# Two modulated mixer blocks followed by two attention and MLP blocks

A Trainium2 kernel in Tile, and a series of changes to it. Each change is traced through the code, then its result is given.

The kernel runs `block1` twice, which mixes sliding-window attention, a gated spatial unit and gated linear attention under a modulation vector, and then `block2` twice, which holds attention and a squared-ReLU MLP. Weights arrive by DMA, are split into high and low parts by the scalar and vector engines, and are multiplied on the tensor engine into PSUM banks of the pools `mm`, `aux` and `fin`. Activations live in tagged rings such as `act`, `pr`, `s` and `y`, where a new tile waits until an earlier tile of its tag has had its last access. The modulation products are computed by generators that `pump` advances between matmul groups, with closures in `late` that add up their partial sums. The framework derives all semaphores from reads and writes in program order.

## The inputs

The reference program's inputs, by name, type and shape:

~~~text
x: float32 [1, 256, 2048]
c: float32 [1, 2048]
positions: int32 [1, 256]
w_mod: float32 [2, 2048, 6144]
b_mod: float32 [2, 6144]
g_pre: float32 [2, 2048]
g_post: float32 [2, 2048]
w_in: float32 [2, 2048, 5648]
w_out: float32 [2, 2048, 2048]
swa_sinks: float32 [2, 16]
sg_w: float32 [2, 8, 128, 128]
sg_b: float32 [2, 8, 128]
sg_ln_g: float32 [2, 512]
sg_ln_b: float32 [2, 512]
gla_w_gate_up: float32 [2, 16, 256]
gla_b_gate: float32 [2, 256]
gla_norm_g: float32 [2, 128]
attn_norm_2: float32 [2, 2048]
w_in_2: float32 [2, 2048, 3648]
q_a_norm_2: float32 [2, 384]
kv_a_norm_2: float32 [2, 128]
w_uq_2: float32 [2, 384, 1536]
w_ukv_2: float32 [2, 128, 2048]
lambda_q1_2: float32 [2, 64]
lambda_k1_2: float32 [2, 64]
lambda_q2_2: float32 [2, 64]
lambda_k2_2: float32 [2, 64]
diff_subln_2: float32 [2, 128]
rel_bias_2: float32 [2, 4, 320]
w_o_2: float32 [2, 2048, 2048]
mlp_norm_2: float32 [2, 2048]
w_up_2: float32 [2, 2048, 8192]
w_down_2: float32 [2, 8192, 2048]
final_norm_2: float32 [2048]
~~~

## The kernel

This version passes the check below. Parts that the changes do not touch are left out, as marked.

~~~python
import itertools
import math
from contextlib import ExitStack
import numpy as np
import concourse.bass as bass
import concourse.tile as tile
from concourse import mybir
from concourse._compat import with_exitstack
F32 = mybir.dt.float32
F32R = mybir.dt.float32r
I32 = mybir.dt.int32
U32 = mybir.dt.uint32
AF = mybir.ActivationFunctionType
ALU = mybir.AluOpType
AX = mybir.AxisListType
PSUM = bass.MemoryType.PSUM
ADD, SUB, MUL, MAX, MIN = ALU.add, ALU.subtract, ALU.mult, ALU.max, ALU.min
P = 128
S = 256
D = 2048
KT = D // P
DEPTH = 2
N1 = DEPTH
N2 = DEPTH
EPS = 1e-6
NEG = -1e30
DFF = 4 * D
C_ID, C_REV, C_ONE = 0, 128, 256
C_INV = 384
C_MISC = C_INV + 8
C_SWA = C_MISC + 8
C_CS = C_SWA + 256
C_LEV = C_CS + 128
C_CUM = C_LEV + 6 * 128
C_TAIL = C_CUM + 128
C_GM = C_TAIL + 128
C_MASK = C_GM + 7 * 128
C_MREV = C_MASK + 256
C_ALIBI = C_MREV + 256
C_END = C_ALIBI + 1024
# ... lines 41 to 81 left out
def kernel_body(
    ctx: ExitStack, tc: tile.TileContext,
    x, c, positions, w_mod, b_mod, g_pre, g_post, w_in, w_out, swa_sinks, sg_w, sg_b, sg_ln_g,
    sg_ln_b, gla_w_gate_up, gla_b_gate, gla_norm_g, attn_norm_2, w_in_2, q_a_norm_2,
    kv_a_norm_2, w_uq_2, w_ukv_2, lambda_q1_2, lambda_k1_2, lambda_q2_2, lambda_k2_2,
    diff_subln_2, rel_rev_2, w_o_2, mlp_norm_2, w_up_2, w_down_2, final_norm_2, cst, out,
):
    nc = tc.nc
    V, A, PE, G = nc.vector, nc.scalar, nc.tensor, nc.gpsimd
    const = ctx.enter_context(tc.tile_pool(name="const", bufs=1))
    wp = ctx.enter_context(tc.tile_pool(name="wp", bufs=3))
    ring = ctx.enter_context(tc.tile_pool(name="ring", bufs=1))
    half = ctx.enter_context(tc.tile_pool(name="half", bufs=5))
    gacc = ctx.enter_context(tc.tile_pool(name="gacc", bufs=1))
    dr = ctx.enter_context(tc.tile_pool(name="dr", bufs=1, space=bass.MemoryType.DRAM))
    sm = ctx.enter_context(tc.tile_pool(name="sm", bufs=36))
    mm = ctx.enter_context(tc.tile_pool(name="mm", bufs=3, space=PSUM))
    aux = ctx.enter_context(tc.tile_pool(name="aux", bufs=4, space=PSUM))
    fin = ctx.enter_context(tc.tile_pool(name="fin", bufs=1, space=PSUM))
    uid = itertools.count()
    BUFS = {"act": 42, "pr": 6, "s": 4, "pT": 3, "y": 4, "k": 6}
    def tm(tag, shape=(P, 512), dt=F32):
        return ring.tile(list(shape), dt, tag=tag, bufs=BUFS[tag], name=f"{tag}{next(uid)}")
    def act_tile():
        return tm("act", (P, 2, S), F32R)
    def small(n=16):
        return sm.tile([P, 16], F32, tag="s", name=f"s{next(uid)}")[:, :n]
    def half_tile():
        return half.tile([P, S], F32, tag="h", name=f"h{next(uid)}")
    def gate_load(t, on):
        V.tensor_copy(out=t[0:1, 0:1], in_=on)
    def bank(pool=None, shape=(P, 512)):
        pool = pool or aux
        return pool.tile(list(shape), F32, tag="b", name=f"b{next(uid)}")
    C_RES = C_SWA
    cs = const.tile([P, C_RES], F32, name="cs")
    nc.sync.dma_start(out=cs, in_=cst[:, :C_RES])
    ident = cs[:, C_ID:C_ID + P]
    rev = cs[:, C_REV:C_REV + P]
    ones = cs[:, C_ONE:C_ONE + P]
    neghalf = cs[:, C_MISC:C_MISC + 1]
    junk = const.tile([P, 512], mybir.dt.bfloat16, name="junk")
    X = [[None] * 4 for _ in range(2)]
    def x_load(src, on=None):
        for n in range(4):
            for t in range(2):
                X[t][n] = tm("act")
                if on is not None:
                    gate_load(X[t][n], on)
                nc.sync.dma_start(out=X[t][n], in_=src[t * P:(t + 1) * P, n * 512:(n + 1) * 512])
    fm = const.tile([P, 3 * P], F32, name="fm")
    fmap = {}
    def fm_load(g, parts, on=None):
        st = tm("y")
        if on is not None:
            gate_load(st, on)
        n = 0
# ... lines 139 to 147 left out
    def both(name, ap):
        return [(name, l) for l in range(DEPTH)], ap.rearrange("l (r p) -> (l r) p", p=P)
    fm_load(0, [(["c"], c.rearrange("l (r p) -> (l r) p", p=P))])
    def fill_fm(on):
        fm_load(1, [both("bmod", b_mod), both("gpre", g_pre)], on)
        fm_load(2, [both("gpost", g_post), both("an", attn_norm_2), both("mn", mlp_norm_2), both("qn", q_a_norm_2),
                    both("kvn", kv_a_norm_2)], on)
    def fv(name, k0=0, n=1):
        o = fmap[name] + k0
        return fm[:, o:o + n]
    sc = const.tile([P, KT], F32, name="sc")
    A.activation(out=sc, in_=fv("c", 0, KT), func=AF.Silu)
    sink_bc = const.tile([P, DEPTH, 16], F32, name="sink_bc")
    def gain_row(ap):
        o = const.tile([P, P], F32, tag="gain", name=f"gain{next(uid)}")
        nc.sync.dma_start(out=o, in_=ap.partition_broadcast(P))
        return o
    sgb = const.tile([P, DEPTH, 8], F32, name="sgb")
    def fill_vectors():
        nc.gpsimd.dma_start(out=sink_bc, in_=swa_sinks.partition_broadcast(P))
        for l in range(DEPTH):
            st = tm("y")
            nc.gpsimd.dma_start(out=st[:8, :P], in_=sg_b[l])
            pb = bank()
            PE.transpose(pb[:, :8], st[:8, :P], ident[:8, :8])
            V.tensor_copy(out=sgb[:, l, :], in_=pb[:, :8])
    lam_init = [0.8 - 0.6 * math.exp(-0.3 * l) for l in range(DEPTH)]
    neglam = const.tile([P, DEPTH], F32, name="neglam")
# ... lines 176 to 190 left out
    def copy(eng, out, in_):
        if eng is A:
            A.copy(out=out, in_=in_)
        else:
            V.tensor_copy(out=out, in_=in_)
    def rstd(ss, n, width):
        a = small(width)
        V.tensor_scalar(out=a, in0=ss, scalar1=1.0 / n, scalar2=EPS, op0=MUL, op1=ADD)
        r = small(width)
        G.tensor_tensor(out=r, in0=a, in1=neghalf.to_broadcast([P, width]), op=ALU.pow)
        return r
    def put(dst, ps, scale=None):
        hi, lo = dst[:, 0, :], dst[:, 1, :]
        if scale is None:
            A.copy(out=hi, in_=ps)
            V.tensor_tensor(out=lo, in0=ps, in1=hi.bitcast(F32), op=SUB)
        else:
            A.activation(out=hi, in_=ps, func=AF.Copy, scale=scale)
            V.scalar_tensor_tensor(out=lo, in0=ps, scalar=scale, in1=hi.bitcast(F32), op0=MUL, op1=SUB)
    def put_sb(dst, full):
        hi, lo = dst[:, 0, :], dst[:, 1, :]
        A.copy(out=hi, in_=full)
        V.tensor_tensor(out=lo, in0=full, in1=hi.bitcast(F32), op=SUB)
    def raw_tile(tag="raw"):
        return wp.tile([P, 1024], F32, tag=tag, bufs={"raw": 5, "rawm": 2}[tag], name=f"{tag}{next(uid)}")
    def split(src, n):
        hi = wp.tile([P, 1024], F32R, tag="hi", name=f"hi{next(uid)}")
        lo = wp.tile([P, 1024], F32R, tag="lo", name=f"lo{next(uid)}")
        A.copy(out=hi[:, :n], in_=src)
        V.tensor_tensor(out=lo[:, :n], in0=src, in1=hi[:, :n].bitcast(F32), op=SUB)
        return hi, lo
    def w_unit(w, k0, n0, n, whole=()):
        for k in range(k0, k0 + 4, 2):
            raw = raw_tile()
            nc.sync.dma_start(
                out=raw[:, :2 * n].rearrange("p (k n) -> p k n", k=2),
                in_=w[k * P:(k + 2) * P, n0:n0 + n].rearrange("(k p) n -> p k n", p=P))
            js = [j for j in range(2) if k + j not in whole]
            parts = [(raw[:, j * n:(j + 1) * n], None) for j in range(2)]
            if js:
                o = js[0] * n
                hi, lo = split(raw[:, o:o + len(js) * n], len(js) * n)
                for i, j in enumerate(js):
                    parts[j] = hi[:, i * n:(i + 1) * n], lo[:, i * n:(i + 1) * n]
            yield (k, parts)
    def three(ps, xa, xb, wh, wl, first, last):
        PE.matmul(ps, lhsT=xa, rhs=wh, start=first, stop=False)
        PE.matmul(ps, lhsT=xa, rhs=wl, start=False, stop=False)
        PE.matmul(ps, lhsT=xb, rhs=wh, start=False, stop=last)
    late = []
    def settle():
        while late:
            late.pop()()
    bg = {"work": iter(()), "rate": 0.0, "due": 0.0}
    def background(gens, rate):
        bg.update(work=itertools.chain(*gens), rate=rate, due=0.0)
    def pump():
        settle()
        bg["due"] += bg["rate"]
        while bg["due"] >= 1.0:
            bg["due"] -= 1.0
            next(bg["work"], None)
    def drain():
        for _ in bg["work"]:
            pass
        settle()
    def gemm_chunk(w, xT, units, n0, n, after_unit=None, whole=()):
        ps = [bank(mm) for _ in range(2)]
        for k0 in units:
            for kk, pairs in w_unit(w, k0, n0, n, whole):
                for j, (wh, wl) in enumerate(pairs):
                    for t in range(2):
                        a = xT[kk + j]
                        if wl is None:
                            PE.matmul(ps[t][:, :n], lhsT=a[:, t * P:(t + 1) * P], rhs=wh, start=kk + j == units[0],
                                      stop=kk + j == units[-1] + 3)
                            continue
                        three(ps[t][:, :n], a[:, 0, t * P:(t + 1) * P], a[:, 1, t * P:(t + 1) * P],
                              wh, wl, kk + j == units[0], kk + j == units[-1] + 3)
            if after_unit:
                after_unit()
        return [p[:, :n] for p in ps]
    def gemm(w, xT, units, chunks, evict, after_unit=None):
        for ci, (n0, n) in enumerate(chunks):
            ps = gemm_chunk(w, xT, units, n0, n, after_unit)
            for t in range(2):
                evict(ci, t, ps[t])
    def softmax(ps, nh, nk, bias, scale, sink=None, rd=None):
        w = nk if sink is None else nk + 1
        s = tm("s", (P, 516))[:, :nh * w].rearrange("p (h k) -> p h k", h=nh)
        if sink is not None:
            V.tensor_copy(out=s[:, :, nk:], in_=sink.unsqueeze(2))
        for sl, ap in bias:
# ... lines 284 to 294 left out
    def turn(srcs, eng, m=None, tag="k"):
        pb = bank()
        for j, a in enumerate(srcs):
            if m is None:
                PE.transpose(pb[:, j * P:(j + 1) * P], a, ident)
            else:
                PE.matmul(pb[:, j * P:(j + 1) * P], lhsT=a, rhs=m, start=True, stop=True)
        o = tm(tag)
        copy(eng, o[:, :len(srcs) * P], pb[:, :len(srcs) * P])
        return o
    def y_turn(dst, ytm):
        for jj in range(0, 4, 2):
            pb = bank(shape=(P, 2, S))
            for j in range(2):
                for t in range(2):
                    PE.transpose(pb[:, j, t * P:(t + 1) * P], ytm[t][:, (jj + j) * P:(jj + j + 1) * P], ident)
            for j in range(2):
                put(dst[jj + j], pb[:, j, :])
    ssx = {}
    def x_done(t, n):
        if n == 0:
            ssx[t] = small(4)
        j = junk
        A.activation(out=j, in_=X[t][n], func=AF.Square, accum_out=ssx[t][:, n:n + 1])
    def x_rstd(t):
        a = small(1)
        V.tensor_reduce(out=a, in_=ssx[t], axis=AX.X, op=ADD)
        return rstd(a, D, 1)
    rope = const.tile([P, 2, 2, 16], F32, name="rope")
    def pieces(v):
        o, rest = [], v
        for _ in range(2):
            e = math.floor(math.log2(rest))
            q = math.floor(rest / 2.0 ** (e - 11)) * 2.0 ** (e - 11)
            o.append(q)
            rest -= q
        return o + [float(np.float32(rest))]
    magic = 1.5 * 2.0 ** 23
    def nearest(src, period):
        k = small(16)
        V.tensor_scalar(out=k, in0=src, scalar1=1.0 / period, scalar2=magic, op0=MUL, op1=ADD)
        V.tensor_scalar(out=k, in0=k, scalar1=-magic, scalar2=None, op0=ADD)
        return k
    def take(src, k, piece):
        V.scalar_tensor_tensor(out=src, in0=k, scalar=-piece, in1=src, op0=MUL, op1=ADD)
# ... lines 340 to 378 left out
    def rotate(buf, nh, cos2, sin2, hf):
        m1 = half_tile() if nh * 2 * hf <= S else tm("s")
        m2 = half_tile() if nh * 2 * hf <= S else tm("y")
        a = m1[:, :nh * 2 * hf].rearrange("p (h d) -> p h d", h=nh)
        b = m2[:, :nh * 2 * hf].rearrange("p (h d) -> p h d", h=nh)
        V.tensor_tensor(out=a, in0=buf, in1=cos2.unsqueeze(1).to_broadcast([P, nh, 2 * hf]), op=MUL)
        V.tensor_tensor(out=b[:, :, :hf], in0=buf[:, :, hf:],
                        in1=sin2[:, :hf].unsqueeze(1).to_broadcast([P, nh, hf]), op=MUL)
        V.tensor_tensor(out=b[:, :, hf:], in0=buf[:, :, :hf],
                        in1=sin2[:, hf:].unsqueeze(1).to_broadcast([P, nh, hf]), op=MUL)
        V.tensor_tensor(out=buf, in0=a, in1=b, op=ADD)
    mod = {}
    def gemv(l, part, k0, nk, eng, tag, into=None):
        if (l, part) not in mod:
            mod[l, part] = const.tile([P, KT], F32, name=f"mod{l}_{part}")
        n = nk * P
        per = 1024 // n
        n0 = part * D + k0 * P
        acc = gacc.tile([P, 1024], F32, tag="gacc", name=f"gacc{next(uid)}")[:, :n]
        for u in range(0, KT, per):
            raw = raw_tile(tag)
            nc.sync.dma_start(
                out=raw.rearrange("p (k n) -> p k n", k=per),
                in_=w_mod[l, u * P:(u + per) * P, n0:n0 + n].rearrange("(k p) n -> p k n", p=P))
            for k in range(per):
                w = raw[:, k * n:(k + 1) * n]
                if u + k == 0:
                    eng.tensor_scalar(out=acc, in0=w, scalar1=sc[:, 0:1], scalar2=None, op0=MUL)
                else:
                    eng.scalar_tensor_tensor(out=acc, in0=w, scalar=sc[:, u + k:u + k + 1], in1=acc, op0=MUL, op1=ADD)
            if u + per == KT:
                def finish():
                    pb = bank(fin) if into is None else into
                    for i in range(nk):
                        PE.matmul(pb[:, i:i + 1], lhsT=acc[:, i * P:(i + 1) * P], rhs=ones[:, 0:1],
                                  start=True, stop=True)
                    if into is None:
                        mod_done(l, part, k0, nk, pb)
                late.append(finish)
            yield
        settle()
    def mod_done(l, part, k0, nk, pb):
        o = mod[l, part][:, k0:k0 + nk]
        V.tensor_tensor(out=o, in0=pb[:, :nk], in1=fv(("bmod", l), part * KT + k0, nk), op=ADD)
        if part == 1:
            V.scalar_tensor_tensor(out=o, in0=o, scalar=1.0, in1=fv(("gpre", l), k0, nk), op0=ADD, op1=MUL)
        elif part == 2:
            V.tensor_tensor(out=o, in0=o, in1=fv(("gpost", l), k0, nk), op=MUL)
    def gemv_pe(l, part, k0, nk, tag, pb):
        for i in range(nk):
            n0 = part * D + (k0 + i) * P
            for u in range(0, KT, 8):
                raw = raw_tile(tag)
                nc.sync.dma_start(
                    out=raw.rearrange("p (k n) -> p k n", k=8),
                    in_=w_mod[l, u * P:(u + 8) * P, n0:n0 + P].rearrange("(k p) n -> p k n", p=P))
                for k in range(8):
                    PE.matmul(pb[:, i:i + 1], lhsT=raw[:, k * P:(k + 1) * P], rhs=sc[:, u + k:u + k + 1],
                              start=(u + k == 0), stop=(u + k == KT - 1))
                yield
    def swa(l, q, kv, zs, yT):
        kb = bank(shape=(P, 2, S))
        for j in range(2):
            for t in range(2):
                PE.transpose(kb[:, j, t * P:(t + 1) * P], kv[t][:, j * P:(j + 1) * P], ident)
        kT = tm("k", (P, 2, S))
        copy(A, kT, kb)
# ... lines 446 to 480 left out
    def gla(l, qk, vg, cg, zs, yT):
# ... lines 482 to 487 left out
        gate_up = half.tile([17, S], F32, tag="h", name=f"gate_up{l}")
# ... lines 489 to 515 left out
        def decay(lv):
            eb = bank()
            for t in range(2):
                for hp in range(2):
                    PE.matmul(eb[:, blocks[2 * t + hp]], lhsT=la[:, t, hp * P:(hp + 1) * P],
                              rhs=gc[lv // 4][:, (lv % 4) * P:(lv % 4 + 1) * P], start=True, stop=True)
            e = tm("s", (P, 516))[:, :512]
            A.activation(out=e, in_=eb, func=AF.Exp)
            return e
# ... lines 525 to 558 left out
        for c_ in range(3):
            t, ci = divmod(c_, 2)
            r = slice(ci * 64, (ci + 1) * 64)
            new = half.tile([P, 2, P], F32, tag="st", bufs=3, name=f"st{next(uid)}")
# ... lines 563 to 609 left out
    def sgate(l, u, v, wT, zs, yT):
        lg, lb = tm("k"), tm("k")
        for a in (lg, lb):
            gate_load(a, v[1][0:1, 0:1])
        nc.sync.dma_start(out=lg, in_=sg_ln_g[l].partition_broadcast(P))
        nc.sync.dma_start(out=lb, in_=sg_ln_b[l].partition_broadcast(P))
        ys = []
        for t in range(2):
            st = small(6)
            V.bn_stats(out=st, in_=v[t])
            mv = small(2)
            V.bn_aggr(out=mv, in_=st)
            r = rstd(mv[:, 1:2], 1, 1)
            V.tensor_scalar(out=v[t], in0=v[t], scalar1=mv[:, 0:1], scalar2=r, op0=SUB, op1=MUL)
            V.tensor_tensor(out=v[t], in0=v[t], in1=lg, op=MUL)
            V.tensor_tensor(out=v[t], in0=v[t], in1=lb, op=ADD)
            V.tensor_tensor(out=u[t], in0=u[t], in1=zs[t][2], op=MUL)
            ob = bank()
            for g in range(8):
                PE.matmul(ob[:, g * 64:(g + 1) * 64], lhsT=wT[g // 4][:, (g % 4) * P:(g % 4 + 1) * P],
                          rhs=v[t][:, g * 64:(g + 1) * 64], start=True, stop=True)
            y = tm("y")
            V.tensor_tensor(out=y.rearrange("p (h d) -> p h d", h=8), in0=ob.rearrange("p (h d) -> p h d", h=8),
                            in1=sgb[:, l, :].unsqueeze(2).to_broadcast([P, 8, 64]), op=ADD)
            V.tensor_tensor(out=y, in0=y, in1=u[t], op=MUL)
            ys.append(y)
        y_turn([yT[8 + j] for j in range(4)], ys)
    CH1 = {"q0": (0, 512), "q1": (512, 512), "kv": (1024, 512), "su": (1536, 512), "sv": (2048, 512),
           "qk": (2560, 512), "v0": (3072, 264), "v1": (3336, 264)}
    CH1.update({f"z{j}": (3600 + 512 * j, 512) for j in range(4)})
    def make_hT(l, n, rb, hT, whole):
        for jj in range(0, 4, 2):
            pb = bank(aux if jj else mm, shape=(P, 2, S))
            for j in range(2):
                for t in range(2):
                    PE.transpose(pb[:, j, t * P:(t + 1) * P], X[t][n][:, (jj + j) * P:(jj + j + 1) * P], ident)
            for j in range(2):
                kt = 4 * n + jj + j
                f = half_tile()
                V.scalar_tensor_tensor(out=f, in0=pb[:, j, :], scalar=mod[l, 1][:, kt:kt + 1], in1=rb, op0=MUL, op1=MUL)
                sh = mod[l, 0][:, kt:kt + 1]
                if kt in whole:
                    hT[kt] = tm("act")[:, :S]
                    A.activation(out=hT[kt], in_=f, func=AF.Identity, bias=sh)
                    continue
                hT[kt] = act_tile()
                hi, lo = hT[kt][:, 0, :], hT[kt][:, 1, :]
                A.activation(out=hi, in_=f, func=AF.Identity, bias=sh)
                V.scalar_tensor_tensor(out=lo, in0=f, scalar=sh, in1=hi.bitcast(F32), op0=ADD, op1=SUB)
    def block1(l, phases, split_k, order, prepare, need_gate, whole=()):
        r = [x_rstd(t) for t in range(2)]
        pb = bank()
        for t in range(2):
            dg = half_tile()
            A.activation(out=dg[:, :P], in_=ident, func=AF.Copy, scale=r[t])
            PE.matmul(pb[:, t * P:(t + 1) * P], lhsT=ones, rhs=dg[:, :P], start=True, stop=True)
        rb = const.tile([P, S], F32, tag="rb", name=f"rb{l}")
        V.tensor_copy(out=rb, in_=pb[:, :S])
        hT, yT, val = {}, {}, {}
        def ytiles(k0, n):
            for k in range(k0, k0 + n):
                yT[k] = act_tile()
        def home(name, t):
            if (name, t) not in val:
                val[name, t] = small(16) if name == "cg" else tm("pr" if name == "kv" else "act")
            return val[name, t]
        def places(name, t, ps):
            if name == "v0":
                return [("v", home("v", t)[:, :264], ps)]
            if name == "v1":
                return [("v", home("v", t)[:, 264:], ps[:, :248]), ("cg", home("cg", t), ps[:, 248:])]
            return [(name, home(name, t), ps)]
        def finish(name, t, src):
            if name in ("q0", "q1"):
                o = val[name, t] = tm("pr")
                for g in range(2):
                    A.copy(out=o.rearrange("p (r g d) -> p g r d", r=4, g=2)[:, g],
# ... lines 687 to 689 left out
            for nm, o, a in places(name, t, src):
                if src is val.get((name, t)):
                    a = o
                if name[0] == "z":
                    A.activation(out=o, in_=a, func=AF.Silu)
                elif name[0] == "s":
                    A.activation(out=o, in_=a, func=AF.Gelu_apprx_tanh)
                elif a is not o:
                    A.copy(out=o, in_=a)
                if name == "kv":
                    rotate(o[:, :256].rearrange("p (h d) -> p h d", h=4)[:, :, :16], 4,
                           rope[:, t, 0, :], rope[:, t, 1, :], 8)
        def project(name, units, first, last):
            ps = gemm_chunk(w_in[l], hT, units, *CH1[name], pump, whole)
            for t in range(2):
                if first and last:
                    finish(name, t, ps[t])
                    continue
                for nm, o, a in places(name, t, ps[t]):
                    if first:
                        A.copy(out=o, in_=a)
                    else:
                        V.tensor_tensor(out=o, in0=a, in1=o, op=ADD)
                if last and name[0] != "v":
                    finish(name, t, val[name, t])
        wT = []
        def get(name):
            return [val[name, t] for t in range(2)]
        def mix(name):
            zs = [[val.get((f"z{j}", t)) for j in range(4)] for t in range(2)]
            if name == "SWA":
                ytiles(0, 8)
                swa(l, [get("q0"), get("q1")], get("kv"), zs, yT)
            elif name == "GLA":
                ytiles(12, 4)
                gla(l, get("qk"), get("v"), get("cg"), zs, yT)
            else:
                for i in range(2):
                    wr = tm("s", (P, 4, P))
                    gate_load(wr[:, 0, :], val["z1", 1][0:1, 0:1])
                    nc.sync.dma_start(out=wr, in_=sg_w[l, 4 * i:4 * i + 4].rearrange("g t s -> t g s"))
                    G.affine_select(out=wr, in_=wr, pattern=[[0, 4], [-1, P]], compare_op=ALU.is_ge, fill=0.0,
                                    base=0, channel_multiplier=1)
                    wT.append(turn([wr[:, j, :] for j in range(4)], A))
                ytiles(8, 4)
                sgate(l, get("su"), get("sv"), wT, zs, yT)
        for p, units in enumerate(phases):
            prepare(p)
            for k0 in units:
                make_hT(l, k0 // 4, rb, hT, whole)
            end = p == len(phases) - 1
            for name in order:
                if name in CH1:
                    if split_k is None or name in split_k:
                        project(name, units, p == 0, end)
                    elif end:
                        project(name, sum(phases, ()), True, True)
                elif end:
                    mix(name)
        ggb = []
        def gate_rows():
            gg = mod[l, 2]
            for n in range(4):
                ggb.append(tm("act"))
                pb = bank()
                for j in range(4):
                    dg = half_tile()
                    A.activation(out=dg[:, :P], in_=ident, func=AF.Copy, scale=gg[:, 4 * n + j:4 * n + j + 1])
                    PE.matmul(pb[:, j * P:(j + 1) * P], lhsT=ones, rhs=dg[:, :P], start=True, stop=True)
                A.copy(out=ggb[n], in_=pb)
        outs = [[None] * 4 for _ in range(2)]
        sso = [small(4) for _ in range(2)]
        def ev_half(ci, t, ps):
            o = tm("act")
            outs[t][ci] = o
            A.copy(out=o, in_=ps)
        def ev_o(ci, t, ps):
            o = outs[t][ci]
            V.tensor_tensor(out=o, in0=ps, in1=o, op=ADD)
            A.activation(out=junk, in_=o, func=AF.Square, accum_out=sso[t][:, ci:ci + 1])
            V.tensor_tensor(out=o, in0=o, in1=ggb[ci], op=MUL)
        chunks = [(512 * j, 512) for j in range(4)]
        gemm(w_out[l], yT, (0, 4, 8), chunks, ev_half, pump)
        x_load(x[0] if l == 0 else spill, val["v", 1][0:1, 0:1])
        need_gate()
        gate_rows()
# ... lines 776 to 778 left out
        for t in range(2):
            a = small(1)
            V.tensor_reduce(out=a, in_=sso[t], axis=AX.X, op=ADD)
            ro.append(rstd(a, D, 1))
        for n in range(4):
            for t in range(2):
                V.scalar_tensor_tensor(out=X[t][n], in0=outs[t][n], scalar=ro[t], in1=X[t][n], op0=MUL, op1=ADD)
                x_done(t, n)
                if l + 1 < N1:
                    nc.sync.dma_start(out=spill[t * P:(t + 1) * P, n * 512:(n + 1) * 512], in_=X[t][n])
    def x_turn(n, gname, dst):
        for jj in range(0, 4, 2):
            pb = bank(shape=(P, 2, S))
            for j in range(2):
                kt = 4 * n + jj + j
                for t in range(2):
                    PE.transpose(pb[:, j, t * P:(t + 1) * P], X[t][n][:, (jj + j) * P:(jj + j + 1) * P], ident)
            for j in range(2):
                kt = 4 * n + jj + j
                dst[kt] = act_tile()
                put(dst[kt], pb[:, j, :], scale=fv(gname, kt))
    def attend(nheads, score, bias, scale, vals, dst, m=None):
        for h0 in range(0, nheads, 4):
            pts = {}
            for t, hs in ((0, range(h0, h0 + 4)), (1, range(h0, h0 + 2)), (1, range(h0 + 2, h0 + 4))):
                nk = P * (t + 1)
                nh = len(hs)
                sb = bank()
                for i, h in enumerate(hs):
                    score(t, h, sb[:, i * nk:(i + 1) * nk], nk)
                e, rd = softmax(sb[:, :nh * nk].rearrange("p (h k) -> p h k", h=nh), nh, nk, bias(t, hs[0], nh), scale)
                V.tensor_tensor(out=e, in0=e, in1=rd.unsqueeze(2).to_broadcast([P, nh, nk]), op=MUL)
                pT = turn([e[:, i, b * P:(b + 1) * P] for i in range(nh) for b in range(t + 1)], A, m, tag="pT")
                for i, h in enumerate(hs):
                    for b in range(t + 1):
                        o = (i * (t + 1) + b) * P
                        pts[t, h, b] = pT[:, o:o + P]
            for h in range(h0, h0 + 4, 2):
                ob = bank(shape=(P, 2, S))
                for i in range(2):
                    for t in range(2):
                        for b in range(t + 1):
                            PE.matmul(ob[:, i, t * P:(t + 1) * P], lhsT=vals(b, h + i), rhs=pts[t, h + i, b],
                                      start=(b == 0), stop=(b == t))
                for i in range(2):
                    dst[h + i] = act_tile()
                    put(dst[h + i], ob[:, i, :])
    gains, last = [], [[], []]
    def block2(l, xT, r):
        units = (0, 4, 8, 12)
        mix = {}
        p0 = [[None, None], [None, None]]
        def ev_p0(ci, t, ps):
            o = tm("k")
            p0[t][ci] = o
            A.activation(out=o[:, :288], in_=ps, func=AF.Copy, scale=r[t])
        gemm(w_in_2[l], xT, units, [(0, 288), (288, 288)], ev_p0)
        pr = [[None] * 3 for _ in range(2)]
        def ev_p(ci, t, ps):
            pr[t][ci] = tm("pr")
            A.activation(out=pr[t][ci], in_=ps, func=AF.Copy, scale=r[t])
        gemm(w_in_2[l], xT, units, [(576, 512)], ev_p)
        rope2 = [small2(t) for t in range(2)]
        kr2 = []
        cqn, ckn = [], []
        for t in range(2):
            a, b = p0[t]
            j = junk
            ss = small(3)
            A.activation(out=j[:, :288], in_=a[:, :288], func=AF.Square, accum_out=ss[:, 0:1])
            A.activation(out=j[:, :96], in_=b[:, :96], func=AF.Square, accum_out=ss[:, 1:2])
            A.activation(out=j[:, :P], in_=b[:, 96:224], func=AF.Square, accum_out=ss[:, 2:3])
            V.tensor_tensor(out=ss[:, 0:1], in0=ss[:, 0:1], in1=ss[:, 1:2], op=ADD)
            rq = rstd(ss[:, 0:1], 384, 1)
# ... lines 853 to 856 left out
            V.tensor_scalar(out=n[:, 384:512], in0=b[:, 96:224], scalar1=rk, scalar2=None, op0=MUL)
            cqn.append(n)
            rotate(b[:, 224:288].unsqueeze(1), 1, rope2[t][:, :64], rope2[t][:, 64:], 32)
            k2 = half_tile()
# ... lines 861 to 930 left out
        def score_a(t, h, o, nk):
            PE.matmul(o, lhsT=qn[h][:, t * P:(t + 1) * P], rhs=kn[h][:, :nk], start=True, stop=False)
            PE.matmul(o, lhsT=qrT[t][:, (h // 2) * P:(h // 2 + 1) * P], rhs=krz[:, h % 2, :nk],
                      start=False, stop=True)
        def bias_a(t, h, nh):
            nk = P * (t + 1)
            return [(slice(0, nh), msk[:, S - nk:S].unsqueeze(1).to_broadcast([P, nh, nk]))]
# ... lines 938 to 999 left out
        def score_c(t, h, o, nk):
            for b in range(t + 1):
                PE.matmul(o[:, b * P:(b + 1) * P], lhsT=qT[t][:, h * P:(h + 1) * P], rhs=kT[b][:, h * P:(h + 1) * P],
                          start=True, stop=True)
        def bias_c(t, h, nh):
            i = 0 if t == 0 else 1 + h // 2
            return [(slice(0, nh), rb[i].rearrange("p (h k) -> p h k", h=nh))]
# ... lines 1007 to 1011 left out
        def ev_o(ci, t, ps):
            xc = X[t][ci]
            V.tensor_tensor(out=xc, in0=ps, in1=xc, op=ADD)
            x_done(t, ci)
            if t == 1:
                x_turn(ci, ("mn", l), mT)
        gemm(w_o_2[l], mix, units, [(512 * j, 512) for j in range(4)], ev_o)
        r2 = []
        for t in range(2):
            a = x_rstd(t)
            b = small(1)
            V.tensor_tensor(out=b, in0=a, in1=a, op=MUL)
            r2.append(b)
        hT = {}
        nT = {}
        def up(qd):
            for g in range(2):
                ps = [bank(aux if g % 2 else mm if f < 3 else fin) for f in range(4)]
                for u in range(4):
                    for kk, pairs in w_unit(w_up_2[l], 4 * u, qd * 1024 + g * 512, 512):
                        for f in range(4):
                            for j, (wh, wl) in enumerate(pairs):
                                a = mT[kk + j]
                                PE.matmul(ps[f], lhsT=wh[:, f * P:(f + 1) * P], rhs=a.rearrange("p a b -> p (a b)"),
                                          start=(kk + j == 0), stop=False)
                                PE.matmul(ps[f][:, S:], lhsT=wl[:, f * P:(f + 1) * P], rhs=a[:, 0, :],
                                          start=False, stop=(kk + j == KT - 1))
                for f in range(4):
                    b = half_tile()
                    A.copy(out=b, in_=ps[f][:, S:])
                    s = half_tile()
                    V.tensor_tensor(out=s, in0=ps[f][:, :S], in1=b, op=ADD)
                    s2 = half_tile()
                    V.scalar_tensor_tensor(out=s2, in0=s, scalar=0.0, in1=s, op0=MAX, op1=MUL)
                    k = qd * 8 + g * 4 + f
                    hT[k] = act_tile()
                    put_sb(hT[k], s2)
        def down(qd):
            def ev(ci, t, ps):
                xc = X[t][ci]
                V.scalar_tensor_tensor(out=xc, in0=ps, scalar=r2[t], in1=xc, op0=MUL, op1=ADD)
                if qd == 7:
                    x_done(t, ci)
                    if l + 1 == N2:
                        last[t].append(tm("s", (P, 516))[:, :512] if t else tm("pr"))
                        if ci < 3:
                            V.tensor_tensor(out=last[t][ci], in0=xc, in1=gains[ci], op=MUL)
                    elif t == 1:
                        x_turn(ci, ("an", l + 1), nT)
            gemm(w_down_2[l], hT, tuple(range(qd * 8, qd * 8 + 8, 4)), [(512 * j, 512) for j in range(4)], ev)
        if l + 1 == N2:
            for n in range(4):
                gains.append(tm("y"))
                gate_load(gains[n], r2[1][0:1, :])
                nc.sync.dma_start(out=gains[n], in_=final_norm_2[n * 512:(n + 1) * 512].partition_broadcast(P))
        up(0)
        for qd in range(1, 8):
            up(qd)
            down(qd - 1)
        down(7)
        return nT
    def small2(t):
        o = rope2_t[t]
        return o
    rope2_c = const.tile([P, 2, 128], F32, name="rope2")
    rope2_t = [rope2_c[:, t, :] for t in range(2)]
    def fill_rope2():
        rp = tm("y")
        nc.gpsimd.dma_start(out=rp[:, :128], in_=cst[:, C_CS:C_CS + 128])
        for t in range(2):
            co, si = rp[:, 64 * t:64 * t + 32], rp[:, 64 * t + 32:64 * t + 64]
            V.tensor_copy(out=rope2_t[t][:, 0:32], in_=co)
            V.tensor_copy(out=rope2_t[t][:, 32:64], in_=co)
            V.tensor_scalar(out=rope2_t[t][:, 64:96], in0=si, scalar1=-1.0, scalar2=None, op0=MUL)
            V.tensor_copy(out=rope2_t[t][:, 96:128], in_=si)
    spill = dr.tile([S, D], F32, name="spill")
    def mods(l, part, *ranges, eng=V, tag="rawm"):
        return [gemv(l, part, k0, nk, eng, tag) for k0, nk in ranges]
    def run(gens):
        for g in gens:
            for _ in g:
                pass
    ORDER = ["q0", "q1", "kv", "z0", "z1", "SWA", "su", "sv", "z2", "SG", "qk", "v0", "v1", "z3", "GLA"]
    def prepare0(p):
        drain()
        if p == 0:
            background(mods(0, 1, (4, 4)) + mods(0, 0, (4, 4)), 16 / UN0)
        elif p == 1:
            fill_rope()
            fill_vectors()
            background(mods(0, 1, (8, 4)) + mods(0, 0, (8, 4)), 16 / UN0)
        elif p == 2:
            background(mods(0, 1, (12, 4)) + mods(0, 0, (12, 4)), 16 / UN0)
        else:
            background(mods(0, 2, (0, 8), (8, 8)) + mods(1, 1, (0, 8)) + mods(1, 0, (0, 8)), 64 / RATE0)
    def prepare1(p):
        drain()
        if p == 0:
            background(mods(1, 1, (8, 8)) + mods(1, 0, (8, 8)), 32 / UN1)
        else:
            background(mods(1, 2, (0, 8), (8, 8)), 32 / RATE1)
    UN0 = 9
    UN1 = 24
    RATE1 = 44
    NPE = 2
    RATE0 = 30
    SPLIT0 = ("q0", "q1", "kv", "z0", "z1", "su", "sv", "z2", "qk", "v0", "v1")
    WHOLE0 = (3, 7, 11, 15)
    pb = bank()
    scale, shift = mods(0, 1, (0, 4), tag="raw")[0], gemv_pe(0, 0, 0, NPE, "raw", pb)
    for i in range(4):
        next(scale)
        next(shift, None)
    fill_fm(None)
    run([scale])
    x_load(x[0])
    for n in range(4):
# ... lines 1129 to 1132 left out
    mask1 = const.tile([P, 512], F32, tag="mask", name="mask1")[:, :S]
# ... lines 1134 to 1139 left out
    if N2:
        fill_lambda()
        fill_rope2()
        msk = const.tile([P, 512], F32, tag="mask", name="msk")
        nc.sync.dma_start(out=msk, in_=cst[:, C_MASK:C_MASK + 512])
        xT = {}
        for n in range(4):
            x_turn(n, ("an", 0), xT)
        for l in range(N2):
            r = [x_rstd(t) for t in range(2)]
            xT = block2(l, xT, r)
        r = [x_rstd(t) for t in range(2)]
        for t in range(2):
            for n in range(4):
                o = last[t][n]
                if n < 2:
                    A.activation(out=o, in_=o, func=AF.Copy, scale=r[t])
                elif n == 2:
                    V.tensor_scalar(out=o, in0=o, scalar1=r[t], scalar2=None, op0=MUL)
                else:
                    V.scalar_tensor_tensor(out=o, in0=X[t][n], scalar=r[t], in1=gains[n], op0=MUL, op1=MUL)
                nc.sync.dma_start(out=out[0, t * P:(t + 1) * P, n * 512:(n + 1) * 512], in_=o)
    else:
        for t in range(2):
            for n in range(4):
                nc.sync.dma_start(out=out[0, t * P:(t + 1) * P, n * 512:(n + 1) * 512], in_=X[t][n])
_INS = ['x', 'c', 'positions', 'w_mod', 'b_mod', 'g_pre', 'g_post', 'w_in', 'w_out', 'swa_sinks', 'sg_w', 'sg_b',
        'sg_ln_g', 'sg_ln_b', 'gla_w_gate_up', 'gla_b_gate', 'gla_norm_g', 'attn_norm_2', 'w_in_2', 'q_a_norm_2',
        'kv_a_norm_2', 'w_uq_2', 'w_ukv_2', 'lambda_q1_2', 'lambda_k1_2', 'lambda_q2_2', 'lambda_k2_2',
        'diff_subln_2', 'rel_bias_2', 'w_o_2', 'mlp_norm_2', 'w_up_2', 'w_down_2', 'final_norm_2']
_OUTS = [((1, S, D), 'float32')]
def _layout(name, a):
    if name == 'rel_bias_2':
        a = np.concatenate([a[..., ::-1], np.repeat(a[..., :1], 64, axis=-1)], axis=-1)
    return np.ascontiguousarray(a)
def kernel(**inputs):
# ... lines 1176 to 1180 left out
    for name, a in named:
        arrays[f"in_{name}_dram"] = a
        args.append(nc.dram_tensor(f"in_{name}_dram", a.shape, mybir.dt.from_np(a.dtype), kind="ExternalInput").ap())
    for i, (shape, dtype) in enumerate(_OUTS):
        dt = mybir.dt.from_np(np.dtype(dtype))
        args.append(nc.dram_tensor(f"out_{i}_dram", shape, dt, kind="ExternalOutput").ap())
# ... lines 1187 to 1191 left out
~~~

## The check

Each version is built for the chip and then run in the instruction-level simulator with its race detector on. The run must end, and the outputs must be finite and agree with the reference within bounds. A version can fail by a data race (a PSUM bank conflict among them), a semaphore race, a deadlock, NaN or inf, wrong values, a read of memory that it has not written, or a refusal by the build. The simulator fills memory that was never written with NaN and refuses most reads of bytes that still belong to an earlier tile. Tile gives a tile its slot at its first write; tiles of one tag take their slots in the order in which the code first writes them, while other ready work may be reordered; a deadlock over slots is found when the kernel is built.

## Change 1, to the kernel above

~~~diff
--- before.py
+++ after.py
@@ -1152,12 +1152,10 @@
         for t in range(2):
             for n in range(4):
                 o = last[t][n]
-                if n < 2:
+                if n % 2:
                     A.activation(out=o, in_=o, func=AF.Copy, scale=r[t])
-                elif n == 2:
+                else:
                     V.tensor_scalar(out=o, in0=o, scalar1=r[t], scalar2=None, op0=MUL)
-                else:
-                    V.scalar_tensor_tensor(out=o, in0=X[t][n], scalar=r[t], in1=gains[n], op0=MUL, op1=MUL)
                 nc.sync.dma_start(out=out[0, t * P:(t + 1) * P, n * 512:(n + 1) * 512], in_=o)
     else:
         for t in range(2):
~~~

The final loop now scales each tile of `last` in place by `r[t]`, alternating the scalar and vector engines by parity of `n`, and drops the separate expression for `n == 3`. Two things are to be checked: whether `last[t][n]` is written in `block2` for every `n` that the loop reads, and whether every output column block carries both its factor from `gains` and one factor `r[t]`.

`last[t].append(tm("s", (P, 516))[:, :512] if t else tm("pr"))` runs for all four values of `ci`. The write into it, `V.tensor_tensor(out=last[t][ci], in0=xc, in1=gains[ci], op=MUL)`, stands under `if ci < 3:`. So `last[t][0]` to `last[t][2]` hold data, and `last[t][3]` has no slot when `block2` returns.

The loop meets that tile first at `t` = 0, `n` = 3. Since 3 % 2 is 1, `A.activation(out=o, in_=o, func=AF.Copy, scale=r[t])` runs, and it is both the first write and the first read of this `pr` tile. Its input is one of the six `pr` slots, whose bytes still belong to an earlier `pr` tile, so the read is refused. A chip would scale and store those stale bytes.

Blocks 0 to 2 carry `gains[n]` and one `r[t]`. Block 3 carries neither `X[t][3]` nor `gains[3]`, because the dropped branch supplied both. That second fault would show only when outputs are compared, after the refused read.

Verdict: it reads memory that it has not written, or goes out of bounds.

Result: the version read memory that it had not written, or went out of bounds.

~~~text
RuntimeError: Attempt to read data for sbuf tensor pr5488_25825 (id: 4673) accessed memory that's potentially conflicting with
  - pr4119_18913 (line 104, id: 3462)
~~~

## Change 2, to the kernel above

~~~diff
--- before.py
+++ after.py
@@ -1053,9 +1053,8 @@
                 if qd == 7:
                     x_done(t, ci)
                     if l + 1 == N2:
-                        last[t].append(tm("s", (P, 516))[:, :512] if t else tm("pr"))
-                        if ci < 3:
-                            V.tensor_tensor(out=last[t][ci], in0=xc, in1=gains[ci], op=MUL)
+                        last[t].append(tm("s"  if t else "pr", (P, 516) if t else (P, 512))[:, :512])
+                        V.tensor_tensor(out=last[t][ci], in0=xc, in1=gains[ci], op=MUL)
                     elif t == 1:
                         x_turn(ci, ("an", l + 1), nT)
             gemm(w_down_2[l], hT, tuple(range(qd * 8, qd * 8 + 8, 4)), [(512 * j, 512) for j in range(4)], ev)
@@ -1152,12 +1151,10 @@
         for t in range(2):
             for n in range(4):
                 o = last[t][n]
-                if n < 2:
+                if n % 2:
                     A.activation(out=o, in_=o, func=AF.Copy, scale=r[t])
-                elif n == 2:
+                else:
                     V.tensor_scalar(out=o, in0=o, scalar1=r[t], scalar2=None, op0=MUL)
-                else:
-                    V.scalar_tensor_tensor(out=o, in0=X[t][n], scalar=r[t], in1=gains[n], op0=MUL, op1=MUL)
                 nc.sync.dma_start(out=out[0, t * P:(t + 1) * P, n * 512:(n + 1) * 512], in_=o)
     else:
         for t in range(2):
~~~

In the last `down`, `last[t][ci]` now receives the product with `gains[ci]` for all four chunks, and the final loop scales every tile in place by `r[t]`, alternating engines. Two things are to be checked: whether all four `last[t]` tiles are fully written before the scaling reads them, and whether the `pr` and `s` slots they take are released by earlier tiles in time.

For `qd == 7` and `l + 1 == N2`, `ev` appends a tile and at once issues `V.tensor_tensor(out=last[t][ci], in0=xc, in1=gains[ci], op=MUL)` for `ci` 0 to 3. Output, `xc` and `gains[ci]` are all 128 by 512, so each of the eight tiles is written whole. The scaling loop comes later in program order and reads the same tiles, so each read waits for its product. `r[t]` comes from the four columns of `ssx[t]`, which `x_done` fills from the unscaled `xc`. Every block therefore carries its gain once and `r[t]` once, and the in-place scaling is elementwise on either engine.

`last[0]` needs four of the six `pr` slots and `last[1]` all four `s` slots. The printed code from `gemm(w_o_2[l], mix, ...)` to the end of `block2` uses, apart from `last`, `act`, `h`, `y`, weight and PSUM tiles and those of the pools `sm` and `const`; its input is `mix`, already in `act` tiles. The earlier `pr` and `s` tiles thus have their last reads ahead of the final `down` and free their slots. Eight new tiles take eight slots, and none must wait for another of them.

Verdict: it passes the check.

Result: the version passed the check.

## Change 3, on top of change 2

~~~diff
--- before.py
+++ after.py
@@ -1148,13 +1148,12 @@
             r = [x_rstd(t) for t in range(2)]
             xT = block2(l, xT, r)
         r = [x_rstd(t) for t in range(2)]
-        for t in range(2):
-            for n in range(4):
-                o = last[t][n]
-                if n % 2:
-                    A.activation(out=o, in_=o, func=AF.Copy, scale=r[t])
-                else:
-                    V.tensor_scalar(out=o, in0=o, scalar1=r[t], scalar2=None, op0=MUL)
+        for n in range(4):
+            fb = tm("y")
+            nc.sync.dma_start(out=fb, in_=final_norm_2[n * 512:(n + 1) * 512].partition_broadcast(P))
+            for t in range(2):
+                o = tm("s")
+                V.scalar_tensor_tensor(out=o, in0=X[t][n], scalar=r[t], in1=fb, op0=MUL, op1=MUL)
                 nc.sync.dma_start(out=out[0, t * P:(t + 1) * P, n * 512:(n + 1) * 512], in_=o)
     else:
         for t in range(2):
~~~

The final loop now reloads each block of `final_norm_2` into a `y` tile and computes the output from `X`, `r[t]` and `fb` into fresh `s` tiles, leaving `last` unread. Two things are to be checked: whether the `s` and `y` slots of `last[1]` and `gains` are released for `o` and `fb`, and whether `X[t][n]` still holds the final unscaled residual when it is read.

`last[1][n]` now has one accessor, the product in `ev`, so its `s` slot is released when that write is done. The loop then makes eight `o` tiles in four `s` slots. Each `o` has one writer and one store, and the fifth takes its slot after the store of an earlier one, which needs nothing from later tiles. The `y` slots are held by the four `gains`, each read by two products, for `t` = 0 and `t` = 1. Once both are done a slot passes to an `fb`, so four `fb` tiles follow four `gains`. The DMA writes all 128 by 512 values of `fb`, and both multiplies wait for it.

`X[t][n]` is last written by `V.scalar_tensor_tensor(out=xc, in0=ps, scalar=r2[t], in1=xc, op0=MUL, op1=ADD)` at `qd` = 7. `x_done` reads it and writes `junk`, and the product writes `last`, so the residual stays unscaled. The new expression multiplies it by `r[t]` and by `fb` once each, into a separate tile, which gives residual times norm times gain for every block.

Verdict: it passes the check.

Result: the version passed the check.

## Change 4, to the kernel above

This one passes the check and is taken as given; later changes start from it.

~~~diff
--- before.py
+++ after.py
@@ -92,14 +92,14 @@
     wp = ctx.enter_context(tc.tile_pool(name="wp", bufs=3))
     ring = ctx.enter_context(tc.tile_pool(name="ring", bufs=1))
     half = ctx.enter_context(tc.tile_pool(name="half", bufs=5))
-    gacc = ctx.enter_context(tc.tile_pool(name="gacc", bufs=1))
+    gacc = ctx.enter_context(tc.tile_pool(name="gacc", bufs=2))
     dr = ctx.enter_context(tc.tile_pool(name="dr", bufs=1, space=bass.MemoryType.DRAM))
     sm = ctx.enter_context(tc.tile_pool(name="sm", bufs=36))
     mm = ctx.enter_context(tc.tile_pool(name="mm", bufs=3, space=PSUM))
     aux = ctx.enter_context(tc.tile_pool(name="aux", bufs=4, space=PSUM))
     fin = ctx.enter_context(tc.tile_pool(name="fin", bufs=1, space=PSUM))
     uid = itertools.count()
-    BUFS = {"act": 42, "pr": 6, "s": 4, "pT": 3, "y": 4, "k": 6}
+    BUFS = {"act": 38, "pr": 6, "s": 4, "pT": 3, "y": 4, "k": 6}
     def tm(tag, shape=(P, 512), dt=F32):
         return ring.tile(list(shape), dt, tag=tag, bufs=BUFS[tag], name=f"{tag}{next(uid)}")
     def act_tile():
@@ -238,14 +238,16 @@
         PE.matmul(ps, lhsT=xa, rhs=wl, start=False, stop=False)
         PE.matmul(ps, lhsT=xb, rhs=wh, start=False, stop=last)
     late = []
-    def settle():
-        while late:
-            late.pop()()
-    bg = {"work": iter(()), "rate": 0.0, "due": 0.0}
+    AGE = 2
+    def settle(age=0):
+        while late and bg["n"] - late[0][0] >= age:
+            late.pop(0)[1]()
+    bg = {"work": iter(()), "rate": 0.0, "due": 0.0, "n": 0}
     def background(gens, rate):
         bg.update(work=itertools.chain(*gens), rate=rate, due=0.0)
     def pump():
-        settle()
+        bg["n"] += 1
+        settle(AGE)
         bg["due"] += bg["rate"]
         while bg["due"] >= 1.0:
             bg["due"] -= 1.0
@@ -414,9 +416,8 @@
                                   start=True, stop=True)
                     if into is None:
                         mod_done(l, part, k0, nk, pb)
-                late.append(finish)
+                late.append((bg["n"], finish))
             yield
-        settle()
     def mod_done(l, part, k0, nk, pb):
         o = mod[l, part][:, k0:k0 + nk]
         V.tensor_tensor(out=o, in0=pb[:, :nk], in1=fv(("bmod", l), part * KT + k0, nk), op=ADD)
@@ -733,19 +734,23 @@
                     wT.append(turn([wr[:, j, :] for j in range(4)], A))
                 ytiles(8, 4)
                 sgate(l, get("su"), get("sv"), wT, zs, yT)
+        def enter(p):
+            prepare(p)
+            for k0 in phases[p]:
+                make_hT(l, k0 // 4, rb, hT, whole)
+        enter(0)
         for p, units in enumerate(phases):
-            prepare(p)
-            for k0 in units:
-                make_hT(l, k0 // 4, rb, hT, whole)
             end = p == len(phases) - 1
-            for name in order:
-                if name in CH1:
-                    if split_k is None or name in split_k:
-                        project(name, units, p == 0, end)
-                    elif end:
-                        project(name, sum(phases, ()), True, True)
-                elif end:
+            now = [n for n in order if end or n in CH1 and (split_k is None or n in split_k)]
+            for i, name in enumerate(now):
+                if not end and i == len(now) - AHEAD:
+                    enter(p + 1)
+                if name not in CH1:
                     mix(name)
+                elif split_k is None or name in split_k:
+                    project(name, units, p == 0, end)
+                else:
+                    project(name, sum(phases, ()), True, True)
         ggb = []
         def gate_rows():
             gg = mod[l, 2]
@@ -1091,6 +1096,7 @@
         for g in gens:
             for _ in g:
                 pass
+        settle()
     ORDER = ["q0", "q1", "kv", "z0", "z1", "SWA", "su", "sv", "z2", "SG", "qk", "v0", "v1", "z3", "GLA"]
     def prepare0(p):
         drain()
@@ -1110,7 +1116,8 @@
             background(mods(1, 1, (8, 8)) + mods(1, 0, (8, 8)), 32 / UN1)
         else:
             background(mods(1, 2, (0, 8), (8, 8)), 32 / RATE1)
-    UN0 = 9
+    AHEAD = 2
+    UN0 = 8
     UN1 = 24
     RATE1 = 44
     NPE = 2
~~~

## Change 5, on top of change 4

~~~diff
--- before.py
+++ after.py
@@ -734,23 +734,19 @@
                     wT.append(turn([wr[:, j, :] for j in range(4)], A))
                 ytiles(8, 4)
                 sgate(l, get("su"), get("sv"), wT, zs, yT)
-        def enter(p):
+        for p, units in enumerate(phases):
             prepare(p)
-            for k0 in phases[p]:
+            for k0 in units:
                 make_hT(l, k0 // 4, rb, hT, whole)
-        enter(0)
-        for p, units in enumerate(phases):
             end = p == len(phases) - 1
-            now = [n for n in order if end or n in CH1 and (split_k is None or n in split_k)]
-            for i, name in enumerate(now):
-                if not end and i == len(now) - AHEAD:
-                    enter(p + 1)
-                if name not in CH1:
+            for name in order:
+                if name in CH1:
+                    if split_k is None or name in split_k:
+                        project(name, units, p == 0, end)
+                    elif end:
+                        project(name, sum(phases, ()), True, True)
+                elif end:
                     mix(name)
-                elif split_k is None or name in split_k:
-                    project(name, units, p == 0, end)
-                else:
-                    project(name, sum(phases, ()), True, True)
         ggb = []
         def gate_rows():
             gg = mod[l, 2]
~~~

The change removes `enter` and returns `block1` to preparing each phase and calling `make_hT` at the top of its loop, keeping aged `late`, two `gacc` buffers and 38 `act` slots. Two things are to be checked: whether `drain` in `prepare` emits every pending `finish` before `make_hT` reads `mod`, and whether 38 `act` slots suffice for the restored order of first writes.

`prepare0` and `prepare1` both start with `drain()`. It runs `bg["work"]` to its end and then calls `settle()` with `age` 0, for which `bg["n"] - late[0][0] >= age` is true of every entry. All matmuls and `mod_done` calls of the queued ranges are thus emitted before the next statement, and `make_hT` stands behind `prepare(p)` in the loop. The columns it reads, such as 4 to 7 from `mods(0, 1, (4, 4))`, precede it in program order. Two `gacc` slots hold the two `gemv` tiles of a set. In the set of four, a `finish` is emitted two pumps after it is queued, while the `gemv` in between takes about seven.

At the top of a phase `make_hT` adds four `hT` tiles for each pair of `X` tiles whose last reads it issues, so `X` and `hT` together stay at 16 or fewer. `home` gives `act` tiles to `q0`, `q1`, four `z`, `su`, `sv`, `qk` and `v`, two each, at most 20. The sum is at most 36 of 38 slots. In the last phase `finish` moves `q0` and `q1` to `pr`, and under `SPLIT0` `z3` has no tile yet at `SWA`, so 16 `hT`, 14 `val` and 8 `yT` tiles make at most 38 there. `sgate` reads six `act` tiles before `y_turn` writes four.

Verdict: it passes the check.

Result: the version passed the check.
